# A change to a kernel

A Trainium2 kernel in raw Bass. Each change is traced through the code before it is run; then its result is given, and at the end why.

## The inputs

From the reference program:

~~~python
D_MODEL = 1024
BATCH = 1
SEQ = 256
DEPTH = 1
DEC_BATCH = 1
DEC_SEQ = 512
PAST_LEN = 128
D_REC = 512
N_REC_HEADS = 8
REC_HEAD = D_REC // N_REC_HEADS
CONV_W = 4
CONV_LEFT = 2
LRU_C = 8.0
D_SGU = 512
N_SGU_HEADS = 8
SGU_HEAD = D_SGU // N_SGU_HEADS
CHUNK = 128
D_MIX = D_REC + D_SGU
D_IN = 2 * D_REC + 2 * D_SGU
N_GROUPS = 4
N_EXP_PER_GROUP = 4
N_EXPERTS = N_GROUPS * N_EXP_PER_GROUP
TOP_K = 2
D_EXPERT = 512
D_PLE = 256
EPS = 1e-6
kernel_name = "hymba_style_rglru_sgu_hiermoe_encoder"
~~~

The reference program's inputs, by name, type and shape:

~~~text
x_prompt: float32 [1, 256, 1024]
x_sample: float32 [1, 512, 1024]
p_prompt: float32 [1, 1, 256, 256]
p_sample: float32 [1, 1, 512, 256]
g_mix: float32 [1, 1024]
w_in: float32 [1, 1024, 2048]
conv_w: float32 [1, 4, 512]
conv_b: float32 [1, 512]
lru_w_a: float32 [1, 2, 8, 64, 64]
lru_b_a: float32 [1, 2, 512]
lru_w_x: float32 [1, 2, 8, 64, 64]
lru_b_x: float32 [1, 2, 512]
lru_lambda: float32 [1, 2, 512]
sgu_ln_g: float32 [1, 512]
sgu_ln_b: float32 [1, 512]
sgu_w_s: float32 [1, 8, 128, 128]
sgu_b_s: float32 [1, 8, 128]
g_rec_out: float32 [1, 512]
g_sgu_out: float32 [1, 512]
w_out: float32 [1, 1024, 1024]
g_ffn: float32 [1, 1024]
w_router_group: float32 [1, 1024, 4]
b_router_group: float32 [1, 4]
w_router_expert: float32 [1, 1024, 16]
b_router_expert: float32 [1, 16]
w_exp_gate: float32 [1, 16, 1024, 512]
w_exp_up: float32 [1, 16, 1024, 512]
w_exp_down: float32 [1, 16, 512, 1024]
g_ple: float32 [1, 1024]
w_ple_gate: float32 [1, 1024, 1024]
w_ple_proj: float32 [1, 256, 1024]
g_final: float32 [1024]
~~~

## The kernel

This version passes the check below. Parts that the changes do not touch are left out, as marked.

~~~python
from contextlib import ExitStack
import concourse.bass as bass
from concourse import mybir
F32 = mybir.dt.float32
F32R = mybir.dt.float32r
BF16 = mybir.dt.bfloat16
I32 = mybir.dt.int32
ALU = mybir.AluOpType
ACT = mybir.ActivationFunctionType
AX = mybir.AxisListType
P = 128
D = 1024
KD = D // P
NPROMPT, NSAMPLE = 256, 512
NTOK = NPROMPT + NSAMPLE
NT = NTOK // P
# ... lines 17 to 21 left out
NG, NEG = 4, 4
NE = NG * NEG
DE = 512
F4 = DE // P
DPLE = 256
EPS = 1e-6
CAP = 160
CAP2 = CAP - P
# ... lines 30 to 39 left out
def hybrid_encoder_kernel(nc, x_prompt, x_sample, p_prompt, p_sample, g_mix, w_in, conv_w, conv_b, lru_w_a,
                          lru_b_a, lru_w_x, lru_b_x, lru_lambda, sgu_ln_g, sgu_ln_b, sgu_w_s, sgu_b_s,
                          g_rec_out, g_sgu_out, w_out, g_ffn, w_router_group, b_router_group,
                          w_router_expert, b_router_expert, w_exp_gate, w_exp_up, w_exp_down, g_ple,
# ... lines 44 to 49 left out
    with ExitStack() as ctx:
        def sb(name, shape, dt=F32):
            return ctx.enter_context(nc.sbuf_tensor(name, shape, dt))
        def sem(name):
            return ctx.enter_context(nc.semaphore(name))
# ... lines 55 to 62 left out
        regT, regTR = region("regT", [P, KD * NTOK])
# ... lines 64 to 67 left out
        def slot3(s):
            return ring[:, s, :].rearrange("p (k n) -> p k n", k=KD)
# ... lines 70 to 74 left out
        nT_hi = regTR[:, :].rearrange("p (i k t) -> p k i t", i=NT, k=KD)
        nT_lo = hR[:, :, :].rearrange("p i (k t) -> p k i t", k=KD)
# ... lines 77 to 81 left out
        n3T_hi, n3T_lo = (regTR[:, 0:4 * D].rearrange("p (b a k t) -> p b a k t", b=2, a=2, k=KD)[:, :, a] for a in range(2))
        yg_buf = [regT[:, 4 * D:5 * D], regT[:, 5 * D:6 * D], regX[:, NT * DPLE:NT * DPLE + D],
                  wsT[:, :, :].rearrange("p h t -> p (h t)")]
        n2T_buf = regR[:, 0:2 * D].rearrange("p (b k t) -> p b k t", b=2, k=KD)
# ... lines 86 to 91 left out
        ident = sb("ident", [P, P])
# ... lines 93 to 100 left out
        wr = sb("wr", [P, KD, NG + NE])
        br = sb("br", [P, NG + NE])
# ... lines 103 to 112 left out
        idsi = sb("idsi", [P, NE + 1], I32)
        idsi2 = sb("idsi2", [CAP2, NE + 1], I32)
        idsf = sb("idsf", [P, 2, NE])
# ... lines 116 to 133 left out
        moe = {}
        at = 0
        for b in range(2):
            moe["xg", b] = regT[:, at:at + D]
            moe["y", b] = regN[:, at:at + D]
            at += D
        for b in range(2):
            moe["xg2", b] = regT[0:CAP2, at:at + D]
            moe["y2", b] = regN[0:CAP2, at:at + D]
            at += D
        for b in range(2):
            moe["xT", b] = (regT if b == 0 else regN)[:, at:at + KD * CAP].rearrange("p (k s) -> p k s", k=KD)
        p_tm = early[:, 2048:2048 + NT * DPLE].rearrange("p (i d) -> p i d", i=NT)
        pT = regX[:, 0:NT * DPLE].rearrange("p (k t) -> p k t", k=2)
# ... lines 148 to 155 left out
        spare = at + KD * CAP
# ... lines 157 to 165 left out
        bank = [ctx.enter_context(nc.psum_tensor(f"bank{b}", [P, 512], F32)) for b in range(8)]
# ... lines 167 to 171 left out
        filled = sem("filled")
        act_drained = sem("act_drained")
        dve_drained = sem("dve_drained")
        act_seq, dve_seq, pool_seq = sem("act_seq"), sem("dve_seq"), sem("pool_seq")
# ... lines 176 to 187 left out
        lo_ready = {u: sem(f"lo_ready_{u}") for u in SPLIT}
        nT_high, ys_high, rec_high, n3T_high = sem("nT_high"), sem("ys_high"), sem("rec_high"), sem("n3T_high")
        route_max, route_exp, chosen, routed = sem("route_max"), sem("route_exp"), sem("chosen"), sem("routed")
        slots_ready = sem("slots_ready")
        ids_sum, ramp_ready = sem("ids_sum"), sem("ramp_ready")
        turn_go, gather_go = sem("turn_go"), sem("gather_go")
# ... lines 194 to 199 stand in the diff
        down_high_done, down_low_done = sem("down_high_done"), sem("down_low_done")
        ylo_full, yhi_full = sem("ylo_full"), sem("yhi_full")
        tlo_full, thi_full = sem("tlo_full"), sem("thi_full")
        ylo_drained, yhi_drained = sem("ylo_drained"), sem("yhi_drained")
        y_stored = [sem("y_stored0"), sem("y_stored1")]
        yg_in = [sem(f"yg_in{b}") for b in range(NYG)]
        p_in = sem("p_in")
# ... lines 207 to 210 left out
        groups = [(f"nT{i}{j}", "dve") for i in range(NT) for j in range(2)]
        groups += [("par", "dve")]
        groups += [(f"xr{c}{s}", "dve") for c in range(C4) for s in range(2)]
        groups += [(f"wsT{j}", "act") for j in range(2)]
        gates_right = [f"gr{c}{s}" for c in range(C4) for s in range(2)]
        fillers = [["v0", "v1", "v2", "v3"], ["v4", "v5", "u0", "u1"], ["u2", "u3", "u4", "u5"],
                   [f"mix{hh}" for hh in range(NH)] + gates_right]
        for c in range(C4):
            groups += [(f"gate{c}{d}{g}{s}", "act") for d in range(2) for g in range(2) for s in range(2)]
            groups += [(x, "dve" if x[:3] == "mix" else "act") for x in fillers[c]]
        ys_order = [(c, s) for s in range(2) for c in range(C4)]
        groups += [(f"ysT{c}{s}", "dve") for c, s in ys_order]
# ... lines 223 to 239 stand in the diff
            seen[who] += 1
            drain_count[name] = seen[who]
        NGROUP = len(groups)
        late = [(f"pp{i}{j}", "act") for i in range(NT - 2) for j in range(2)]
        for i in range(NT + 1):
            if i < NT:
# ... lines 246 to 250 left out
        for n, (name, who) in enumerate(late):
            number[name] = NGROUP + n
            seen[who] += 1
            drain_count[name] = seen[who]
        allgroups = groups + late
        drainer = dict(allgroups)
        def ps(name):
            return bank[number[name] % 8]
        def wait_full(eng, name):
            eng.wait_ge(filled, number[name] + 1)
        def wait_drained(eng, name):
            eng.wait_ge(act_drained if drainer[name] == "act" else dve_drained, drain_count[name])
        def wait_bank(pe, name):
            n = number[name]
            if n >= 8 and not NGROUP <= n < NGROUP + 8:
                wait_drained(pe, allgroups[n - 8][0])
# ... lines 267 to 290 left out
        glog = tiny(NT * NG).rearrange("p (i n) -> p i n", i=NT)
        elog = tiny(NT * NE).rearrange("p (n e) -> p n e", e=NEG)
        gmax, gidx, gsum = tiny(NT), tiny(NT), tiny(NT)
        gsh, gexp, gone, gcand = (tiny(NT * NG).rearrange("p (i n) -> p i n", i=NT) for _ in range(4))
        el2, one1, one2, ecand = (tiny(NT * NE).rearrange("p (n e) -> p n e", e=NEG) for _ in range(4))
        m1g, m2g, e_idx = tiny(NT * NG), tiny(NT * NG), tiny(NT * NG)
# ... lines 297 to 299 left out
        oh1, oh2, chose, prefix, rank, slotm, lt = (w.rearrange("p (i e) -> p i e", i=NT) for w in work[:7])
# ... lines 301 to 308 left out
        T_NUM, T_EXP, T_COUNT = 0, 1, 16
# ... lines 310 to 316 left out
        def split_high(act, unit, loads=16):
            lo, hi = SPLIT[unit]
            act.wait_ge(ring_in[lo], loads)
            for q in range(4):
                c = slice(q * QW, (q + 1) * QW)
                nc.scalar.activation(ringR[:, hi, c], ring[:, lo, c], ACT.Copy).then_inc(hi_ready[unit], 1)
# ... lines 323 to 328 left out
        def both_parts(unit):
            return tuple(ringR[:, s, :].rearrange("p (k n) -> p k n", k=KD) for s in reversed(SPLIT[unit]))
        before = {0: 2, 1: 1, 2: 1, 3: 1, 4: 1, 5: 0}
        block = ctx.enter_context(nc.Block())
        @block.sync
        def _(sp):
# ... lines 335 to 348 left out
            for g, src in enumerate((lru_w_a, lru_w_x)):
# ... lines 350 to 359 left out
            sp.dma_start(wr[:, :, 0:NG], w_router_group.rearrange("(k p) n -> p k n", p=P)).then_inc(wr_in, 16)
            sp.dma_start(wr[:, :, NG:], w_router_expert.rearrange("(k p) n -> p k n", p=P)).then_inc(wr_in, 16)
            sp.dma_start(br[:, 0:NG], b_router_group[0].partition_broadcast(P)).then_inc(wr_in, 16)
            sp.dma_start(br[:, NG:], b_router_expert[0].partition_broadcast(P)).then_inc(wr_in, 16)
# ... lines 364 to 377 left out
            for i in range(NT):
                sp.dma_start(p_tm[:, i, :], token_rows(p_prompt, p_sample, i)).then_inc(p_in, 16)
            for j, (s, last) in enumerate(((3, "v5"), (0, "u5"))):
# ... lines 381 to 385 left out
            def load_weights(s, src, e, waits):
                for sm, value in waits:
                    sp.wait_ge(sm, value)
                w = src[bass.ds(e, 1), :, :].rearrange("a r n -> (a r) n")
                dst = ring[:, s, :].rearrange("p (k n) -> p k n", k=F4) if src is w_exp_down else slot3(s)
                sp.dma_start(dst, w.rearrange("(k p) n -> p k n", p=P)).then_inc(ring_in[s], 16)
            def load_expert(par, e, waits):
                for s, src, wait in zip(moe_slots(par), (w_exp_gate, w_exp_up, w_exp_down), waits):
                    load_weights(s, src, e, wait)
            full = lambda name: (filled, number[name] + 1)
            load_weights(3, w_exp_down, 0, [full(f"out{NT - 1}0r")])
# ... lines 397 to 403 stand in the diff
                    done = 2 * i + par - 1
                    gu, down = [(gu_full, 2 * done)], [(yhi_full, done), (thi_full, done)]
                    load_expert(par, 2 * i + par, (gu, gu, down))
            sp.wait_ge(routed, 1)
            more = sp.value_load(table[0:1, T_NUM:T_NUM + 1], min_val=0, max_val=MAX_OVER)
            with sp.If(more > 0):
                with sp.Fori(0, more) as j:
                    e = sp.value_load(table[0:1, bass.ds(j + T_EXP, 1)], min_val=0, max_val=NE - 1)
# ... lines 412 to 417 left out
            for a, s in enumerate((1, 2)):
# ... lines 419 to 428 left out
        def _(pool):
            nc.gpsimd.memset(wbd, 0.0).then_inc(consts, 1)
            nc.gpsimd.memset(zeros[:], 0.0).then_inc(consts, 1)
            nc.gpsimd.memset(ident[:], 0.0).then_inc(consts, 1)
            nc.gpsimd.memset(tri[:], 1.0).then_inc(consts, 1)
            pool.wait_ge(consts, 4)
            nc.gpsimd.affine_select(out=ident[:], in_=ident[:], compare_op=ALU.not_equal, fill=1.0, base=0,
# ... lines 436 to 459 left out
            def norm_rstd(k, tiles=range(NT)):
                for i in tiles:
# ... lines 462 to 477 left out
            norm_rstd(1)
            pool.wait_ge(n2_stored, 16 * NT)
            def gather(par, ids, ids2, count):
                def rows(n):
                    nc.gpsimd.indirect_dma_start(moe["xg", par][0:n, :], None, n2_dram,
# ... lines 483 to 489 stand in the diff
                    return
                with pool.If(count < FEW + 1):
                    rows(FEW)
                with pool.Else():
                    rows(P)
                with pool.If(count < P + 1):
                    further_rows(NO_ROWS)
                with pool.Else():
                    further_rows(CAP2)
            def count_of(r):
                return pool.value_load(table[0:1, bass.ds(r + T_COUNT, 1)], min_val=0, max_val=NTOK)
            pool.wait_ge(ids_ready, 2)
            pool.sem_inc(gather_go, 1)
            for r in range(2):
                gather(r, idsi[:, r:r + 1], idsi2[:, r:r + 1], None)
            pool.wait_ge(routed, 1)
            for r in range(2, NE + 1):
                count = count_of(r)
                pool.wait_ge(t_full, 3 * (r - 1))
                gather(r % 2, idsi[:, r:r + 1], idsi2[:, r:r + 1], count)
            more = pool.value_load(table[0:1, T_NUM:T_NUM + 1], min_val=0, max_val=MAX_OVER)
            with pool.If(more > 0):
                with pool.Fori(0, more) as j:
                    count = count_of(NE + j)
                    pool.wait_ge(t_full, 3 * (NE + 1 + j))
                    pool.wait_ge(ids_ready, 2 * (j + 2))
                    pool.sem_inc(gather_go, 1)
                    gather(0, overi[:, 0:1], overi[0:CAP2, 1:2], count)
# ... lines 518 to 523 left out
            for i in range(NT):
                for a in range(2):
# ... lines 526 to 528 left out
                    nc.gpsimd.indirect_dma_start(yg(n), None, y_dram,
                                                 bass.IndirectOffsetOnAxis(ap=slots[:, a, i:i + 1], axis=0)).then_inc(yg_in[n % NYG], 16)
# ... lines 531 to 539 left out
        def _(pe):
            pe.wait_ge(consts, 16)
            def transposes(name, parts):
                wait_bank(pe, name)
                at = 0
                for src, n in parts:
                    q = nc.tensor.transpose(ps(name)[:src.shape[1], at:at + n], src, ident[0:n, 0:n])
                    at += n
                q.then_inc(filled, 1)
            def product(name, out, pairs):
                wait_bank(pe, name)
                for k, (a, b) in enumerate(pairs):
                    q = nc.tensor.matmul(out, a, b, start=(k == 0), stop=(k == len(pairs) - 1))
                q.then_inc(filled, 1)
            def product3(name, out, terms, quarters=None):
                wait_bank(pe, name)
                passes = [(a[i], b[j]) for a, b in terms for i, j in ((0, 0), (0, 1), (1, 0))]
                for n, (a, b) in enumerate(passes):
# ... lines 558 to 565 left out
            def norm_transposes(prefix, k, tiles=range(NT)):
                for i in tiles:
# ... lines 568 to 576 left out
            def channel_major(unit, c, s):
# ... lines 578 to 580 left out
                product3(name, ps(name)[:, 0:n], [([x[:, k, c * P:(c + 1) * P] for x in w], n_cols(k, t0 // P, n // P)) for k in range(KD)],
# ... lines 582 to 588 left out
            def filler(name):
                if name[0] in "vu":
                    i, w = int(name[1]), both_parts(name[0])
                    pe.wait_ge(lo_ready[name[0]], 4)
                    product3(name, ps(name)[:, :], [(n_tile(k, i), [x[:, k, :] for x in w]) for k in range(KD)])
                elif name[:3] == "mix":
# ... lines 595 to 598 left out
                    product(name, ps(name)[:, 0:NT * HD].rearrange("p (i c) -> p i c", i=NT),
# ... lines 600 to 603 left out
            for c in range(C4):
# ... lines 605 to 607 left out
                for d in range(2):
                    for g in range(2):
                        w = wbd[:, ((d * 2 + g) * C4 + c) * P:((d * 2 + g) * C4 + c + 1) * P]
                        for s, (t0, n) in enumerate(SEGS):
                            name = f"gate{c}{d}{g}{s}"
                            product(name, ps(name)[:, 0:n], [(w, xc[:, c, t0:t0 + n])])
                for name in fillers[c]:
                    filler(name)
            for c, s in ys_order:
                tiles = ((0, 1, 2, 3), (4, 5))[s]
                if c == 0:
                    pe.wait_ge(us_scaled, tiles[-1] + 1)
                transposes(f"ysT{c}{s}", [(u_tm[:, i, c * P:(c + 1) * P], P) for i in tiles])
            def out_product(i, j, g):
# ... lines 622 to 624 left out
                product3(name, ps(name)[:, :], [([x[:, c, i * P:(i + 1) * P] for x in src], [x[:, row + c, :] for x in w]) for c in range(C4)])
            pe.wait_ge(lo_ready["wo0"], 4)
            for g, i in first_half:
# ... lines 628 to 635 left out
                for t in range(NT):
                    for c in range(C4):
                        q = nc.tensor.matmul(ps("ssq")[:, t:t + 1], gr[:, c, t * P:(t + 1) * P], ones[:, 0:1],
                                             start=(c == 0), stop=(c == C4 - 1))
                q.then_inc(filled, 1)
                pe.wait_ge(rec_g, C4)
            pe.wait_ge(lo_ready["wo1"], 4)
            pe.wait_ge(wr_in, 16 * 4)
            for i in range(NT + 2):
# ... lines 645 to 662 stand in the diff
                out = ps("rank")[:, i * NE:(i + 1) * NE]
                parts = [(onesb, t) for t in range(i)] + ([(tri, i)] if i < NT else [])
# ... lines 665 to 672 stand in the diff
                for out, part in ((bank[5][:, 0:2 * NE], slice(0, P)), (bank[5][0:CAP2, 2 * NE:4 * NE], slice(P, CAP))):
                    for n, (a, t) in enumerate(pairs):
                        q = nc.tensor.matmul(out, place_of[a][:, t, part], named[a][:, t, :, :].rearrange("p e u -> p (e u)"),
                                             start=(n == 0), stop=(n == len(pairs) - 1))
                q.then_inc(ids_full, 1)
            def over_ids(j):
                pe.wait_ge(onehot_ready, j + 5)
                for t in range(NT):
                    nc.tensor.matmul(bank[5][:, 0:2], onehot[:, t, 0:P], tokid[:, t, :], start=(t == 0), stop=(t == NT - 1))
                for t in range(NT):
                    q = nc.tensor.matmul(bank[5][0:CAP2, 2:4], onehot[:, t, P:CAP], tokid[:, t, :], start=(t == 0), stop=(t == NT - 1))
                q.then_inc(ids_full, 1)
            def turn(part, par, t_at):
                if not (isinstance(t_at, int) and t_at == 0 and part == 0):
                    pe.wait_ge(t_drained, 3 * t_at + part)
                    pe.sem_inc(turn_go, 1)
                for a in range(4 if part < 2 else KD):
                    if part < 2:
                        k = 4 * part + a
# ... lines 692 to 697 stand in the diff
                half, col = f // 2, (f % 2) * 256
                for b, s in ((2 * half, sg), (2 * half + 1, su)):
                    for k in range(KD):
                        q = nc.tensor.matmul(bank[b][:, col:col + n], slot3(s)[:, k, f * P:(f + 1) * P], moe["xT", par][:, k, 0:n],
                                             start=(k == 0), stop=(k == KD - 1))
                return q
# ... lines 704 to 711 left out
            def by_size(count, body, sizes=CLASSES):
# ... lines 713 to 716 left out
                with pe.If(count < low[-1] + 1):
                    by_size(count, body, low)
                with pe.Else():
                    by_size(count, body, sizes[len(low):])
            def one_round(r, par, loads, prev_hidden, turn_next):
                count = pe.value_load(table[0:1, bass.ds(r + T_COUNT, 1)], min_val=0, max_val=NTOK)
                sg, su, sd = moe_slots(par)
                pe.wait_ge(t_drained, 3 * (turn_next[1] if turn_next else r + 1))
                pe.wait_ge(ring_in[sg], loads[0])
                pe.wait_ge(ring_in[su], loads[1])
                for half in range(2):
                    if prev_hidden is not None:
                        pe.wait_ge(hid_done, 2 * prev_hidden + half + 1)
                    def body(n, half=half):
                        hidden(2 * half, par, n)
                        hidden(2 * half + 1, par, n).then_inc(gu_full, 1)
                    by_size(count, body)
# ... lines 734 to 739 stand in the diff
                pe.wait_ge(down_low_done, 8 * (r + 1))
                if prev_hidden is not None:
                    pe.wait_ge(ylo_drained, 2 * r)
                    pe.wait_ge(yhi_drained, 2 * r)
                for half in range(2):
                    pe.wait_ge(hid_done, 2 * r + half + 1)
                    for j in range(2):
                        q = down(bank[6 + j], par, 0, P, j, (2 * half, 2 * half + 1))
                        if half == 1:
                            q.then_inc((ylo_full, yhi_full)[j], 1)
                    if half == 0 and turn_next:
                        turn(2, 1 - par, turn_next[1])
                if turn_next:
                    pe.wait_ge(t_drained, 3 * (r + 2))
                with pe.If(count < P + 1):
                    pe.sem_inc(tlo_full, 1)
                    pe.sem_inc(thi_full, 1)
                with pe.Else():
# ... lines 758 to 771 stand in the diff
            with pe.Fori(1, NE // 2) as i:
                main_round(i, 0, False)
                main_round(i, 1, False)
            more = pe.value_load(table[0:1, T_NUM:T_NUM + 1], min_val=0, max_val=MAX_OVER)
            with pe.If(more > 0):
                with pe.Fori(0, more) as j:
# ... lines 778 to 784 stand in the diff
                    one_round(NE + j, 0, [16 * (before[s] + 1 + NE // 2 + j) for s in moe_slots(0)], NE - 1 + j, None)
            pe.wait_ge(ylo_drained, 2 * (NE + more))
# ... lines 787 to 793 stand in the diff
                    name = f"pp{i}{j}"
                    product(name, ps(name)[:, :], [(pT[:, k, i * P:(i + 1) * P], ring[:, 3, k * D + j * 512:k * D + (j + 1) * 512]) for k in range(2)])
            for i in range(NT - 2):
                embed(i)
            for i in range(NT + 1):
                if i < NT:
# ... lines 800 to 802 left out
                if i >= 1:
                    for j in range(2):
                        wait_drained(pe, f"n3T{i - 1}{j}")
                    for j in range(2):
# ... lines 807 to 809 left out
                        product3(name, ps(name)[:, :], [([n3T_hi[:, b, k, :], n3T_lo[:, b, k, :]], [x[:, k, :] for x in both_parts(f"pg{j}")]) for k in range(KD)])
        @block.scalar
        def _(act):
# ... lines 813 to 816 left out
            def drain(name, out, func=ACT.Identity, view=None, **kw):
                wait_full(act, name)
                nc.scalar.activation(out, ps(name)[:, 0:out.free_size()] if view is None else view, func, **kw).then_inc(act_drained, 1)
            def high_nT(i):
                for j in range(2):
                    name = f"nT{i}{j}"
                    wait_full(act, name)
                    nc.scalar.activation(nT_hi[:, 4 * j:4 * j + 4, i, :], ps(name)[:, :].rearrange("p (k t) -> p k t", k=4),
                                         ACT.Copy).then_inc(nT_high, 1)
# ... lines 826 to 835 left out
            for j in range(2):
                name = f"wsT{j}"
                drain(name, wsT[:, 4 * j:4 * j + 4, :], view=ps(name)[:, :].rearrange("p (h t) -> p h t", h=4))
            split_high(act, "u")
            def fill(name):
                if name[0] == "v":
                    drain(name, v_tm[:, int(name[1]), :], ACT.Gelu_apprx_tanh)
                elif name[0] == "u":
                    drain(name, u_tm[:, int(name[1]), :], ACT.Gelu_apprx_tanh)
                elif name[:2] == "gr":
                    t0, n = SEGS[int(name[3])]
                    wait_full(act, "mix7")
                    drain(name, gr[:, int(name[2]), t0:t0 + n], ACT.Gelu_apprx_tanh)
            for c in range(C4):
# ... lines 850 to 853 left out
                for d in range(2):
                    col = d * C4 + c
                    for g, dst in enumerate((TR[d], TI[d])):
                        for s, (t0, n) in enumerate(SEGS):
                            drain(f"gate{c}{d}{g}{s}", dst[:, t0:t0 + n], ACT.Tanh, scale=0.5, bias=hb[:, g * 8 + col:g * 8 + col + 1])
# ... lines 859 to 884 left out
            for c, s in ys_order:
# ... lines 886 to 888 left out
                nc.scalar.activation(ys_hi[:, c, t0:t0 + n], ps(name)[:, 0:n], ACT.Copy,
# ... lines 890 to 892 left out
                nc.scalar.activation(gr[:, c, :], xc[:, c, :], ACT.Square).then_inc(rec_sq, 1)
            for c in range(C4):
                nc.scalar.activation(xc_hi[:, c, :], xc[:, c, :], ACT.Copy, scale=chan[:, G_REC + c:G_REC + c + 1]).then_inc(rec_high, 1)
            act.dma_start(gB[:], g_ffn[0].partition_broadcast(P)).then_inc(gB_in, 16)
            split_high(act, "wo1", 32)
            wait_full(act, "ssq")
# ... lines 899 to 921 stand in the diff
                    act.wait_ge(hid_done, 2 * r - 1 + half)
                nc.scalar.activation(silu[:, 2 * half:2 * half + 2, :],
                                     bank[2 * half][:, :].rearrange("p (f s) -> p f s", f=2)[:, :, 0:CAP], ACT.Silu).then_inc(silu_done, 1)
            def hid_high_half(r, half):
                act.wait_ge(hid_raw, 2 * r + half + 1)
                nc.scalar.activation(hid_hi[:, 2 * half:2 * half + 2, :], hid[:, 2 * half:2 * half + 2, :], ACT.Copy).then_inc(hid_high, 1)
            def down_high(par, loads):
                act.wait_ge(ring_in[moe_slots(par)[2]], loads)
                for f in range(F4):
                    for j in range(2):
                        nc.scalar.activation(down_hi[f][j], down_part(par, f, j), ACT.Copy).then_inc(down_high_done, 1)
            def y_out(r, par, first, store_count):
                count = act.value_load(table[0:1, bass.ds(r + T_COUNT, 1)], min_val=0, max_val=NTOK)
# ... lines 935 to 937 left out
                nc.scalar.activation(moe["y", par][:, 512:D], bank[7][:, :], ACT.Copy).then_inc(yhi_drained, 1)
                act.wait_ge(thi_full, r + 1)
                nc.scalar.activation(moe["y2", par][:, 512:D], bank[5][0:CAP2, :], ACT.Copy).then_inc(yhi_drained, 1)
# ... lines 941 to 943 left out
                with act.If(count < FEW + 1):
                    act.dma_start(y_dram[bass.ds(r * CAP, FEW), :], moe["y", par][0:FEW, :]).then_inc(y_stored[par], 16)
                with act.Else():
                    act.dma_start(y_dram[bass.ds(r * CAP, P), :], moe["y", par]).then_inc(y_stored[par], 16)
                with act.If(count < P + 1):
                    act.dma_start(y_dram[bass.ds(r * CAP + P, NO_ROWS), :], moe["y2", par][0:NO_ROWS, :]).then_inc(y_stored[par], 16)
                with act.Else():
                    act.dma_start(y_dram[bass.ds(r * CAP + P, CAP2), :], moe["y2", par]).then_inc(y_stored[par], 16)
            def main_round(i, par, first):
                r = 2 * i + par
                down_high(par, 16 * (before[moe_slots(par)[2]] + 1 + i))
                silu_half(r, 0, first)
                turned(0, 1 - par, r + 1)
                hid_high_half(r, 0)
                silu_half(r, 1, first)
                hid_high_half(r, 1)
# ... lines 960 to 970 stand in the diff
            with act.Fori(1, NE // 2) as i:
                main_round(i, 0, False)
                main_round(i, 1, False)
            more = act.value_load(table[0:1, T_NUM:T_NUM + 1], min_val=0, max_val=MAX_OVER)
            with act.If(more > 0):
                with act.Fori(0, more) as j:
                    for part in range(3):
                        turned(part, 0, NE + 1 + j)
# ... lines 979 to 984 left out
            def take_embed(i):
                for j in range(2):
                    drain(f"pp{i}{j}", pp_sb[2 * i + j])
# ... lines 988 to 997 left out
            for i in range(-2, NT + 1):
                if 0 <= i < NT:
                    for j in range(2):
                        name = f"n3T{i}{j}"
                        wait_full(act, name)
                        nc.scalar.activation(n3T_hi[:, i % 2, 4 * j:4 * j + 4, :], ps(name)[:, :].rearrange("p (k t) -> p k t", k=4),
                                             ACT.Copy).then_inc(n3T_high, 1)
# ... lines 1005 to 1012 left out
                for j in range(2):
# ... lines 1014 to 1018 left out
                    nc.scalar.activation(sig[:, n % 2, :], ps(name)[:, :], ACT.Sigmoid).then_inc(act_drained, 1)
                sumsq(i - 1, fsum[:, i - 1:i], h_ready, 2 * i, fin_sumsq)
        @block.vector
        def _(dve):
# ... lines 1023 to 1025 left out
            def drain(name, make):
                wait_full(dve, name)
                make(ps(name)).then_inc(dve_drained, 1)
# ... lines 1029 to 1033 left out
            def low_nT(i):
                for j in range(2):
                    dve.wait_ge(nT_high, 2 * i + j + 1)
                    drain(f"nT{i}{j}", lambda b: V.tensor_tensor(nT_lo[:, 4 * j:4 * j + 4, i, :], b[:, :].rearrange("p (k t) -> p k t", k=4),
# ... lines 1038 to 1045 left out
            drain("par", lambda b: V.tensor_copy(chan[:, :], b[:, 0:NPAR]))
# ... lines 1047 to 1050 left out
            for c in range(C4):
# ... lines 1052 to 1065 left out
                for s, (t0, n) in enumerate(SEGS):
                    name = f"xr{c}{s}"
                    wait_full(dve, name)
                    x = ps(name)
# ... lines 1070 to 1087 left out
            def take_mix(hh):
# ... lines 1089 to 1092 left out
                drain(name, lambda b: V.scalar_tensor_tensor(out=uu, in0=b[:, 0:NT * HD].rearrange("p (i c) -> p i c", i=NT),
# ... lines 1094 to 1126 left out
            for at, (c, s) in enumerate(ys_order):
                t0, n = ((0, 512), (512, 256))[s]
                dve.wait_ge(ys_high, at + 1)
                drain(f"ysT{c}{s}", lambda b: V.scalar_tensor_tensor(out=ys_lo[:, c, t0:t0 + n], in0=b[:, 0:n], scalar=chan[:, G_SGU + c:G_SGU + c + 1],
# ... lines 1131 to 1139 left out
            def add_out(i, j, g):
                hs = h[:, i, j * 512:(j + 1) * 512]
                name = f"out{i}{j}{g}"
                if g == "r":
                    drain(name, lambda b: V.scalar_tensor_tensor(out=hs, in0=b[:, :], scalar=rrstd[:, i:i + 1], in1=hs, op0=ALU.mult, op1=ALU.add))
                else:
                    drain(name, lambda b: V.tensor_tensor(hs, b[:, :], hs, ALU.add))
                dve.wait_ge(dve_drained, drain_count[name])
            for n, (g, i) in enumerate(first_half):
                if g == "ssq":
                    drain("ssq", lambda b: V.tensor_copy(rsum, b[:, 0:NT]))
# ... lines 1151 to 1158 left out
            def take_n2T(i):
                drain(f"n2T{i}0", lambda b: V.tensor_copy(n2T_buf[:, i % 2, 0:4, :], b[:, :].rearrange("p (k t) -> p k t", k=4)))
            def take_logits(i):
                wait_full(dve, f"route{i}")
                post(V.tensor_tensor(glog[:, i, :], ps(f"route{i}")[:, 0:NG], br[:, 0:NG], ALU.add))
                drain(f"route{i}", lambda b: V.tensor_tensor(elog[:, i * NG:(i + 1) * NG, :].rearrange("p g e -> p (g e)"), b[:, NG:NG + NE],
                                                             br[:, NG:], ALU.add))
            for i in range(NT):
                add_out(i, 1, "s")
                if i >= 1:
                    normalise(1, i - 1, 2, NT + i - 1, rstd)
                add_out(i, 1, "r")
                if i >= 1:
# ... lines 1172 to 1182 stand in the diff
            experts = [P, NT * NG, NEG]
            gi, gim = (x[:, 0:4].unsqueeze(1).to_broadcast(groups4) for x in (iota, iota4))
            ei, eim = (x[:, 0:4].unsqueeze(1).to_broadcast(experts) for x in (iota, iota4))
            def first_max(x, mx, idx, onehot, cand, index, index_less, size):
                wide = lambda a: a.unsqueeze(2).to_broadcast(size)
                return [lambda: V.tensor_reduce(mx, x, AX.X, ALU.max),
# ... lines 1189 to 1202 left out
            o4 = lambda oh: oh.rearrange("p i (g e) -> p (i g) e", g=NG)
# ... lines 1204 to 1208 left out
            for a, oh in enumerate((oh1, oh2)):
# ... lines 1210 to 1217 left out
            wait_full(dve, "rank")
            ranks = ps("rank")[:, 0:NT * NE].rearrange("p (i e) -> p i e", i=NT)
# ... lines 1220 to 1225 left out
                                place[a].unsqueeze(2).to_broadcast([P, NT, CAP]), ALU.is_equal).then_inc(onehot_ready, 1)
            link(V.scalar_tensor_tensor(out=pick, in0=ranks, scalar=1.0, in1=chose, op0=ALU.add, op1=ALU.mult))
            post(V.tensor_scalar(rankm[:, 0:NE, :], pick.rearrange("p i e -> p e i"), -1.0, None, ALU.add))
            link(V.tensor_copy(rank, ranks))
            V.tensor_copy(nexp, ps("rank")[:, NT * NE:(NT + 1) * NE]).then_inc(dve_drained, 1)
            dve.wait_ge(ids_full, 1)
# ... lines 1232 to 1239 stand in the diff
                V.tensor_tensor(onehot, ramp.unsqueeze(1).to_broadcast([P, NT, CAP]),
                                rankm[:, bass.ds(e, 1), :].rearrange("p a i -> p (a i)").unsqueeze(2).to_broadcast([P, NT, CAP]),
                                ALU.is_equal).then_inc(onehot_ready, 1)
# ... lines 1243 to 1248 stand in the diff
                V.tensor_copy(overi[:, 0:1], overf[:, 0:1]).then_inc(ids_ready, 1)
                V.tensor_copy(overi[0:CAP2, 1:2], overf[0:CAP2, 1:2]).then_inc(ids_ready, 1)
            for b in range(4):
                post(V.memset(bank[b][:, :].rearrange("p (f s) -> p f s", f=2)[:, :, CLASSES[0]:CAP], 0.0))
            post(V.memset(bank[5][0:CAP2, 4 * NE:], 0.0))
            post(V.memset(table[:], 0))
            post(V.memset(idsi[:, NE:NE + 1], 0))
            post(V.memset(idsi2[:, NE:NE + 1], 0))
            post(V.memset(base, 1.0))
            for q in range(4):
                (post if q < 3 else link)(V.tensor_scalar(oq[:, q, :], nexp, float(CAP * (q + 1)), None, ALU.is_gt))
# ... lines 1260 to 1287 left out
            link(V.tensor_scalar(lt, rank, float(CAP), None, ALU.is_lt))
# ... lines 1289 to 1293 left out
            link(V.tensor_tensor(slotm, slotm, rank, ALU.add))
            for a, oh in enumerate((oh1, oh2)):
# ... lines 1296 to 1299 left out
            def hid_half(r, half):
                dve.wait_ge(silu_done, 2 * r + half + 1)
                V.tensor_tensor(hid[:, 2 * half:2 * half + 2, :], silu[:, 2 * half:2 * half + 2, :],
                                bank[2 * half + 1][:, :].rearrange("p (f s) -> p f s", f=2)[:, :, 0:CAP], ALU.mult).then_inc(hid_raw, 1)
# ... lines 1304 to 1311 left out
            def y_out(r, par, store_count):
# ... lines 1313 to 1315 left out
                V.tensor_copy(moe["y", par][:, 0:512], bank[6][:, :]).then_inc(ylo_drained, 1)
                dve.wait_ge(tlo_full, r + 1)
                V.tensor_copy(moe["y2", par][:, 0:512], bank[4][0:CAP2, :]).then_inc(ylo_drained, 1)
# ... lines 1319 to 1329 left out
                    main_round(i, par)
            more = dve.value_load(table[0:1, T_NUM:T_NUM + 1], min_val=0, max_val=MAX_OVER)
            with dve.If(more > 0):
                with dve.Fori(0, more) as j:
                    e = dve.value_load(table[0:1, bass.ds(j + T_EXP, 1)], min_val=0, max_val=NE - 1)
                    dve.wait_ge(ids_full, j + 1)
# ... lines 1336 to 1342 stand in the diff
                    y_out(NE + j, 0, 32 * (NE // 2 + j))
            def final_norm(i):
                dve.wait_ge(fin_rstd, i + 1)
                dve.wait_ge(gF_in, 16)
                V.scalar_tensor_tensor(out=ntok[:, i, :], in0=h[:, i, :], scalar=frstd[:, i:i + 1], in1=gF,
                                       op0=ALU.mult, op1=ALU.mult).then_inc(fin_norm, 1)
            split_low(dve, V, "pg0")
            for i in range(-2, NT + 1):
                if 0 <= i < NT:
                    for j in range(2):
                        dve.wait_ge(n3T_high, 2 * i + j + 1)
                        drain(f"n3T{i}{j}", lambda b: V.tensor_tensor(n3T_lo[:, i % 2, 4 * j:4 * j + 4, :], b[:, :].rearrange("p (k t) -> p k t", k=4),
# ... lines 1355 to 1359 left out
                for t in added_at(i):
                    for a, wt in enumerate((wt1, wt2)):
# ... lines 1362 to 1380 left out
_INS = ["x_prompt", "x_sample", "p_prompt", "p_sample", "g_mix", "w_in", "conv_w", "conv_b", "lru_w_a", "lru_b_a",
        "lru_w_x", "lru_b_x", "lru_lambda", "sgu_ln_g", "sgu_ln_b", "sgu_w_s", "sgu_b_s", "g_rec_out", "g_sgu_out",
        "w_out", "g_ffn", "w_router_group", "b_router_group", "w_router_expert", "b_router_expert", "w_exp_gate",
        "w_exp_up", "w_exp_down", "g_ple", "w_ple_gate", "w_ple_proj", "g_final"]
_SQUEEZE = {"x_prompt": 1, "x_sample": 1, "p_prompt": 2, "p_sample": 2, "w_in": 1, "conv_w": 1, "lru_w_a": 1,
            "lru_b_a": 1, "lru_w_x": 1, "lru_b_x": 1, "lru_lambda": 1, "sgu_w_s": 1, "sgu_b_s": 1, "w_out": 1,
            "w_router_group": 1, "w_router_expert": 1, "w_exp_gate": 1, "w_exp_up": 1, "w_exp_down": 1,
# ... lines 1388 to 1405 left out
~~~

## The check

Each version is built for the chip and then run in the instruction-level simulator with its race detector on. The run must end, and the outputs must be finite and agree with the reference within bounds. A version can fail by a data race, a semaphore race, a deadlock, NaN or inf, wrong values, a read of memory that it has not written, or a refusal by the build. The simulator fills memory that was never written with NaN and refuses most reads of bytes that still belong to an earlier tile. The race detector takes semaphore waits and drains, with what follows from them, as order. Queue order serves between TensorE's matmuls and transposes, except in the row-tile case below; on another engine it does not order a compute instruction's write after an earlier compute instruction's read, whatever the distance. It also counts as data races, when nothing orders them, two engines on one PSUM bank and 32-partition quadrant, reads included; two matmuls from different row tiles of one tiling mode into one bank and quadrant; and two Pool instructions in which different Q7 cores both read or both write the same 16 partitions, the cores being counted from each operand's start partition. A wait on an engine's compute instruction covers its earlier compute instructions. Most reads of SBUF or PSUM bytes last written under another tensor's name are refused, padding included.

## Change 1, to the kernel above

~~~diff
--- before.py
+++ after.py
@@ -194,6 +194,7 @@
         last_over, store_go = sem("last_over"), sem("store_go")
         onehot_ready, ids_full, ids_ready = sem("onehot_ready"), sem("ids_full"), sem("ids_ready")
         gathered = [sem("gathered0"), sem("gathered1")]
+        further = [sem("further0"), sem("further1")]
         t_full, t_drained = sem("t_full"), sem("t_drained")
         gu_full, silu_done, hid_done = sem("gu_full"), sem("silu_done"), sem("hid_done")
         hid_raw, hid_high = sem("hid_raw"), sem("hid_high")
@@ -223,17 +224,17 @@
         first_half = [("s", i) for i in range(4)] + [("ssq", 0)] + [("r", i) for i in range(4)]
         first_half += [(g, i) for i in range(4, NT) for g in "sr"]
         groups += [("ssq" if g == "ssq" else f"out{i}0{g}", "dve") for g, i in first_half]
-        pT_groups = [(f"pT{k}{s}", "act" if s else "dve") for k in range(2) for s in range(2)]
+        pT_groups = [(f"pT{k}{s}", "act") for k in range(2) for s in range(2)]
         for i in range(NT + 2):
             if i < NT:
                 groups += [(f"out{i}1{g}", "dve") for g in "sr"]
             if i == NT:
-                groups += pT_groups
+                groups += [(f"route{i - 2}", "dve")]
             if 1 <= i <= NT:
                 groups += [(f"n2T{i - 1}{j}", "act" if j else "dve") for j in range(2)]
-            if i >= 2:
+            if i >= 2 and i != NT:
                 groups += [(f"route{i - 2}", "dve")]
-        groups += [("rank", "dve")]
+        groups += pT_groups + [("rank", "dve")]
         number = {name: n for n, (name, _) in enumerate(groups)}
         drain_count, seen = {}, {"act": 0, "dve": 0}
         for name, who in groups:
@@ -397,7 +398,7 @@
             load_weights(4, w_exp_gate, 1, [])
             load_weights(1, w_exp_gate, 0, [full(f"out{NT - 1}1r")])
             load_weights(2, w_exp_up, 0, [])
-            load_weights(5, w_exp_up, 1, [full("pT11"), (gathered[0], 32), (gathered[1], 32)])
+            load_weights(5, w_exp_up, 1, [full("pT11"), (gathered[0], 16), (gathered[1], 16), (further[0], 16), (further[1], 16)])
             load_weights(0, w_exp_down, 1, [])
             with sp.Fori(1, NE // 2) as i:
                 for par in range(2):
@@ -483,7 +484,7 @@
                                                  bass.IndirectOffsetOnAxis(ap=ids[0:n, :], axis=0)).then_inc(gathered[par], 16)
                 def further_rows(n):
                     nc.gpsimd.indirect_dma_start(moe["xg2", par][0:n, :], None, n2_dram,
-                                                 bass.IndirectOffsetOnAxis(ap=ids2[0:n, :], axis=0)).then_inc(gathered[par], 16)
+                                                 bass.IndirectOffsetOnAxis(ap=ids2[0:n, :], axis=0)).then_inc(further[par], 16)
                 if count is None:
                     rows(P)
                     further_rows(CAP2)
@@ -645,18 +646,21 @@
                 if i < NT:
                     for g in "sr":
                         out_product(i, 1, g)
+                def route(t):
+                    for j in range(2):
+                        wait_drained(pe, f"n2T{t}{j}")
+                    name = f"route{t}"
+                    product(name, ps(name)[:, 0:NG + NE], [(n2T_buf[:, t % 2, k, :], wr[:, k, :]) for k in range(KD)])
                 if i == NT:
-                    pe.wait_ge(p_in, 16 * NT)
-                    for k in range(2):
-                        for s, tiles in enumerate(((0, 1, 2, 3), (4, 5))):
-                            transposes(f"pT{k}{s}", [(p_tm[:, t, k * P:(k + 1) * P], P) for t in tiles])
+                    route(i - 2)
                 if 1 <= i <= NT:
                     norm_transposes("n2T", 1, [i - 1])
-                if i >= 2:
-                    for j in range(2):
-                        wait_drained(pe, f"n2T{i - 2}{j}")
-                    name = f"route{i - 2}"
-                    product(name, ps(name)[:, 0:NG + NE], [(n2T_buf[:, i % 2, k, :], wr[:, k, :]) for k in range(KD)])
+                if i >= 2 and i != NT:
+                    route(i - 2)
+            pe.wait_ge(p_in, 16 * NT)
+            for k in range(2):
+                for s, tiles in enumerate(((0, 1, 2, 3), (4, 5))):
+                    transposes(f"pT{k}{s}", [(p_tm[:, t, k * P:(k + 1) * P], P) for t in tiles])
             pe.wait_ge(chosen, 1)
             wait_bank(pe, "rank")
             for i in range(NT + 1):
@@ -665,8 +669,6 @@
                 for n, (w, t) in enumerate(parts):
                     q = nc.tensor.matmul(out, w[:], choseb[:, t * NE:(t + 1) * NE], start=(n == 0), stop=(n == len(parts) - 1))
             q.then_inc(filled, 1)
-            wait_drained(pe, "rank")
-            wait_drained(pe, f"n2T{NT - 1}1")
             def all_ids():
                 pe.wait_ge(onehot_ready, 4)
                 pairs = [(a, t) for a in range(2) for t in range(NT)]
@@ -692,6 +694,15 @@
                         q = nc.tensor.transpose(bank[4][:, a * P:(a + 1) * P], moe["xg", par][:, k * P:(k + 1) * P], ident[:])
                     else:
                         q = nc.tensor.transpose(bank[4][:, a * CAP2:(a + 1) * CAP2], moe["xg2", par][:, a * P:(a + 1) * P], ident[0:CAP2, 0:CAP2])
+                q.then_inc(t_full, 1)
+            def first_turn(part):
+                b = bank[(4, 6, 7)[part]]
+                for a in range(4 if part < 2 else KD):
+                    if part < 2:
+                        k = 4 * part + a
+                        q = nc.tensor.transpose(b[:, a * P:(a + 1) * P], moe["xg", 0][:, k * P:(k + 1) * P], ident[:])
+                    else:
+                        q = nc.tensor.transpose(b[:, a * CAP2:(a + 1) * CAP2], moe["xg2", 0][:, a * P:(a + 1) * P], ident[0:CAP2, 0:CAP2])
                 q.then_inc(t_full, 1)
             def hidden(f, par, n):
                 sg, su, _ = moe_slots(par)
@@ -734,6 +745,7 @@
                     if turn_next:
                         if half == 0:
                             pe.wait_ge(gathered[1 - par], turn_next[2])
+                            pe.wait_ge(further[1 - par], turn_next[2])
                             if prev_hidden is not None:
                                 pe.wait_ge(ylo_drained, 2 * r)
                         turn(half, 1 - par, turn_next[1])
@@ -758,14 +770,18 @@
                     down(bank[4], par, P, CAP2, 0, range(F4)).then_inc(tlo_full, 1)
                     down(bank[5], par, P, CAP2, 1, range(F4)).then_inc(thi_full, 1)
             all_ids()
-            pe.wait_ge(gathered[0], 32)
-            for part in range(3):
-                turn(part, 0, 0)
+            wait_drained(pe, "pT11")
+            wait_drained(pe, "rank")
+            pe.wait_ge(gathered[0], 16)
+            for part in range(2):
+                first_turn(part)
+            pe.wait_ge(further[0], 16)
+            first_turn(2)
             pe.wait_ge(routed, 1)
             def main_round(i, par, first):
                 r = 2 * i + par
                 loads = [16 * (before[s] + 1 + i) for s in moe_slots(par)]
-                count = 32 * (i + 1) if par == 0 else 32 * (i + 2)
+                count = 16 * (i + 1) if par == 0 else 16 * (i + 2)
                 one_round(r, par, loads, None if first else r - 1, (None, r + 1, count))
             main_round(0, 0, True)
             main_round(0, 1, False)
@@ -778,7 +794,8 @@
                     pe.wait_ge(ylo_drained, 2 * (NE + j))
                     pe.wait_ge(yhi_drained, 2 * (NE + j))
                     over_ids(j)
-                    pe.wait_ge(gathered[0], 32 * (NE // 2 + 2 + j))
+                    pe.wait_ge(gathered[0], 16 * (NE // 2 + 2 + j))
+                    pe.wait_ge(further[0], 16 * (NE // 2 + 2 + j))
                     for part in range(3):
                         turn(part, 0, NE + 1 + j)
                     pe.wait_ge(t_drained, 3 * (NE + 2 + j))
@@ -787,7 +804,8 @@
             pe.wait_ge(yhi_drained, 2 * (NE + more))
             pe.wait_ge(t_drained, 3 * (NE + 1 + more))
             pe.wait_ge(ids_ready, 2 * (1 + more))
-            pe.wait_ge(gathered[1], 32 * (NE // 2))
+            pe.wait_ge(gathered[1], 16 * (NE // 2))
+            pe.wait_ge(further[1], 16 * (NE // 2))
             pe.wait_ge(ring_in[3], 16 * (1 + NE // 2 + more + 1))
             def embed(i):
                 for j in range(2):
@@ -899,23 +917,23 @@
             for i in range(NT + 1):
                 if i < NT:
                     sumsq(i, ssum[:, NT + i:NT + i + 1], dve_drained, drain_count[f"out{i}1r"])
-                if i == NT:
-                    for k in range(2):
-                        drain(f"pT{k}1", pT[:, k, 512:768])
                 if i >= 1:
                     act.wait_ge(norm_done, NT + i)
                     act.dma_start(n2_dram[(i - 1) * P:i * P, :], ntok[:, i - 1, :]).then_inc(n2_stored, 16)
                     name = f"n2T{i - 1}1"
                     drain(name, n2T_buf[:, (i - 1) % 2, 4:8, :], view=ps(name)[:, :].rearrange("p (k t) -> p k t", k=4))
             act.dma_start(gB[:], g_ple[0].partition_broadcast(P)).then_inc(gB_in, 16)
-            def turned(part, par, t_at):
+            for k in range(2):
+                drain(f"pT{k}0", pT[:, k, 0:512])
+                drain(f"pT{k}1", pT[:, k, 512:768])
+            def turned(part, par, t_at, b=bank[4]):
                 act.wait_ge(t_full, 3 * t_at + part + 1)
                 if part < 2:
                     nc.scalar.activation(moe["xT", par][:, 4 * part:4 * part + 4, 0:P],
-                                         bank[4][:, :].rearrange("p (k s) -> p k s", k=4), ACT.Copy).then_inc(t_drained, 1)
+                                         b[:, :].rearrange("p (k s) -> p k s", k=4), ACT.Copy).then_inc(t_drained, 1)
                 else:
                     nc.scalar.activation(moe["xT", par][:, :, P:CAP],
-                                         bank[4][:, 0:KD * CAP2].rearrange("p (k s) -> p k s", k=KD), ACT.Copy).then_inc(t_drained, 1)
+                                         b[:, 0:KD * CAP2].rearrange("p (k s) -> p k s", k=KD), ACT.Copy).then_inc(t_drained, 1)
             def silu_half(r, half, first):
                 act.wait_ge(gu_full, 2 * r + half + 1)
                 if not first:
@@ -960,11 +978,11 @@
                 turned(1, 1 - par, r + 1)
                 turned(2, 1 - par, r + 1)
                 y_out(r, par, first, None if isinstance(i, int) else 32 * i)
-            for part in range(3):
-                turned(part, 0, 0)
             act.wait_ge(route_max, 1)
             nc.scalar.activation(gexp, gsh, ACT.Exp).then_inc(route_exp, 1)
             nc.scalar.activation(xe, m2, ACT.Exp).then_inc(route_exp, 1)
+            for part in range(3):
+                turned(part, 0, 0, bank[(4, 6, 7)[part]])
             act.wait_ge(slots_ready, 1)
             main_round(0, 0, True)
             main_round(0, 1, False)
@@ -1172,11 +1190,9 @@
                     take_n2T(i - 1)
                 if i >= 2:
                     take_logits(i - 2)
-            for k in range(2):
-                drain(f"pT{k}0", lambda b, k=k: V.tensor_copy(pT[:, k, 0:512], b[:, :]))
             normalise(1, NT - 1, 2, 2 * NT - 1, rstd)
+            take_logits(NT - 2)
             take_n2T(NT - 1)
-            take_logits(NT - 2)
             take_logits(NT - 1)
             dve.wait_ge(dve_drained, drain_count[f"route{NT - 1}"])
             groups4 = [P, NT, NG]
@@ -1232,8 +1248,9 @@
             V.tensor_reduce(idsf[:, 0, :], bank[5][:, 0:2 * NE].rearrange("p (e u) -> p e u", u=2), AX.X, ALU.add).then_inc(ids_sum, 1)
             V.tensor_reduce(idsf[0:CAP2, 1, :], bank[5][0:CAP2, 2 * NE:4 * NE].rearrange("p (e u) -> p e u", u=2),
                             AX.X, ALU.add).then_inc(ids_sum, 1)
+            dve.wait_ge(ids_sum, 1)
+            V.tensor_copy(idsi[:, 0:NE], idsf[:, 0, :]).then_inc(ids_ready, 1)
             dve.wait_ge(ids_sum, 2)
-            V.tensor_copy(idsi[:, 0:NE], idsf[:, 0, :]).then_inc(ids_ready, 1)
             V.tensor_copy(idsi2[:, 0:NE], idsf[0:CAP2, 1, :]).then_inc(ids_ready, 1)
             def make_onehot(j, e, ramp):
                 dve.wait_ge(ids_full, j + 1)
@@ -1243,6 +1260,7 @@
             def take_ids(j, gathered_before):
                 dve.wait_ge(ids_full, j + 2)
                 dve.wait_ge(gathered[0], gathered_before)
+                dve.wait_ge(further[0], gathered_before)
                 V.tensor_reduce(overf[:, 0:1], bank[5][:, 0:2], AX.X, ALU.add).then_inc(ids_sum, 1)
                 V.tensor_reduce(overf[0:CAP2, 1:2], bank[5][0:CAP2, 2:4], AX.X, ALU.add).then_inc(ids_sum, 1)
                 dve.wait_ge(ids_sum, 2 * (j + 2))
@@ -1336,7 +1354,7 @@
                     V.tensor_scalar(iota_o, iota[:], offs[:, bass.ds(j, 1)], None, ALU.add).then_inc(ramp_ready, 1)
                     dve.wait_ge(ramp_ready, j + 1)
                     make_onehot(j, e, iota_o)
-                    take_ids(j, 32 * (NE // 2 + 1 + j))
+                    take_ids(j, 16 * (NE // 2 + 1 + j))
                     split_down(NE + j, 0)
                     hid_half(NE + j, 0)
                     hid_half(NE + j, 1)
~~~

### Trace

**Step 1. Hunks in order.**
- `further` adds two semaphores.
- The `groups` list moves: `pT*` goes to the end before `rank`, all drained by "act"; `route4` moves ahead of `n2T50`. PSUM banks shift.
- The SP load into slot 5 waits `gathered` 16 and `further` 16 each.
- `further_rows` increments `further[par]`.
- PE gets `route(t)`; the pT transposes follow the loop.
- PE loses two `wait_drained` calls before `all_ids`.
- `first_turn` uses banks 4, 6, 7.
- `one_round`, `main_round`, overflow and tail waits are split into two semaphores of 16.
- ACT drains all four pT groups; `turned` takes a bank; the Exps move before the first `turned` calls.
- DVE loses the pT0 drains, takes `route4` earlier, and waits `ids_sum` 1 before `idsi`.
- `take_ids` and its call get the new counts.

**Step 2. Group numbers.** nT 12, par 1, xr 8, wsT 2 make 23. Gates 32 and fillers 4+4+4+16 bring 83. ysT 8 makes 91, and `first_half` 4+1+4+4 makes 104. From 104: out01 104-105; i=1 106-109; i=2 110-114; i=3 115-119; i=4 120-124; i=5 125-129 (`n2T40` 127, `n2T41` 128, `route3` 129). In the new code i=6 gives `route4` 130, `n2T50` 131, `n2T51` 132; i=7 gives `route5` 133; then `pT00` 134, `pT01` 135, `pT10` 136, `pT11` 137, `rank` 138. The total is unchanged at 139.
Banks modulo 8: `route4` 2, `n2T50` 3, `n2T51` 4, `route5` 5, `pT00` 6, `pT01` 7, `pT10` 0, `pT11` 1, `rank` 2. `first_turn` on 4, 6, 7 after `wait_drained(pe, "pT11")` agrees with this numbering.

**Step 3. Is `route4` ahead of `n2T50` consistent on all engines?** PE: `route(i - 2)`, then `norm_transposes("n2T", 1, [i - 1])`. DVE: `take_logits(NT - 2)`, then `take_n2T(NT - 1)`, then `take_logits(NT - 1)`. The list agrees. `n2T_buf[:, t % 2]` is buffer 0 for t=4 and buffer 1 for t=5, and buffer 1 was last read by `route3`, earlier on PE. DVE's write follows the transposes it waits for, which follow `route3` on PE.

**Step 4. Does `all_ids` in bank 5 still find it free?** Bank 5 held `route5`, drained by DVE. `pe.wait_ge(onehot_ready, 4)` needs DVE increments issued after that drain, and DVE waited `dve_drained` for `route5` itself. The removed waits covered `rank` and `n2T51`; `n2T51` is already waited for in `route(5)`.

**Step 5. Banks 4, 6, 7 in `first_turn`.** Bank 4 held `n2T51`, waited for in `route(5)`. Banks 6 and 7 held `pT00` and `pT01`, drained by ACT before `pT11`, which PE waits for. Both `turned` and `first_turn` name `(4, 6, 7)[part]`. These are ordered.

**Step 6. Who else touches banks 0 and 1 next?** DVE, before PE's `hidden`:
`for b in range(4): post(V.memset(bank[b][:, :].rearrange("p (f s) -> p f s", f=2)[:, :, CLASSES[0]:CAP], 0.0))`.
Previously banks 0, 1, 2 held `route4`, `route5`, `rank`, all drained by DVE. Bank 3 held ACT's `pT01` (131), whose drain preceded `n2T51`'s, waited for by PE before `route5`, hence before `rank`. Now banks 0 and 1 hold `pT10` and `pT11`, read by ACT through `drain(f"pT{k}0", pT[:, k, 0:512])` and `drain(f"pT{k}1", ...)` with k=1. Does anything order those reads before the memset?

**Step 7. Chains from ACT to DVE.** Between the pT drains and the end of the rounds ACT signals only through `act_drained`, `route_exp` and, later, `t_drained` and the round semaphores.
- `act_drained`: PE's pT waits are for 126 to 129, and `rank` waits for `route4`. The wait for `pT11` stands after `all_ids()`, whose last matmul increments `ids_full`. So DVE's `dve.wait_ge(ids_full, 1)` carries nothing about `pT10` or `pT11`.
- `filled` for `rank` shows that PE filled pT, not that ACT read it.
- `route_exp`: some DVE routing lines are left out. In the passing version ACT ran `turned(part, 0, 0)` before the Exps. Those need `t_full`, which needs `gathered[0]`, which needs `ids_ready` 2 from DVE. A DVE wait on `route_exp` before `ids_ready` would have deadlocked that version, so none stands there. From `ids_ready` to the memsets the lines are printed: only definitions lie between.
- `ids_sum` is DVE's own. Pool's last link with ACT before `gather` is `n2_stored`, incremented by DMAs issued before the pT drains.

No chain remains in the printed lines. Whether a left-out DVE line waits directly on `act_drained` cannot be seen; the old layout gave no need for one.

**Step 8. Do the accesses conflict?** `pT10` fills 512 columns and `pT11` 256. ACT reads bank 0 columns 0 to 511 and bank 1 columns 0 to 255; DVE writes columns `CLASSES[0]` to 159 of each 256-column half, all partitions. The bytes overlap; even disjoint columns would conflict, since the Trainium skill's PSUM page says two engines on one bank and quadrant collide, regardless of address. Likely timing puts ACT first, but that is not an order.

**Step 9. Split counts.** `gathered[0]` gets 16 for r=0,2,…,16, nine in all; `gathered[1]` gets eight. `main_round(0, 0)` waits `gathered[1]` 16, which r=1 supplies; `main_round(0, 1)` waits `gathered[0]` 32, r=2. At i=4 the values are 80 and 96; at i=7 128 and 144. The overflow wait 16·(10+j) and `take_ids` 16·(9+j) fit. Each semaphore has one DMA per gather, so 16 means that DMA landed, as the Trainium skill's DMA page requires of a full increment.

**Step 10. Deadlock and the rest.** `route_max` comes from DVE without needing the first turns, so moving the Exps earlier adds no cycle. `idsi` waits `ids_sum` 1, the first reduce on one in-order engine; Pool still waits for both copies. `first_turn` omits `turn_go` increments; no printed line waits on it. Slot 5 keeps `full("pT11")`, so the later p_tm reads are covered.

**Step 11. Finding.** The forecast is an unordered pair on PSUM banks 0 and 1: ACT's reads for `pT10`/`pT11` against DVE's memsets. It is independent of routing data and comes before the expert rounds. No other fault was found; the remaining doubt is an unseen DVE wait.

Verdict before the run: it fails with a data race (chance of passing: 10 in 100).

### Result

The version failed with a data race.

~~~text
PsumBankConflict: PSUM bank conflict (core 0): DVE WRITE(bank0) and the earlier Activation READ(bank0) both use PSUM bank 0, partitions 0-31, and nothing orders them: the earlier instruction is Activation instruction #166 and engine DVE is only synchronized with Activation instructions through #162.
Prior Instruction I-4604 : ACT Activation wait:S[filled]>=137 out=[dt.float32@regX_59_set+768:[[3072, 128], [1, 512]]] in=[dt.float32@bank0_set:[[512, 128], [1, 512]], 0, 1, 0] func=ActivationFunctionType.Identity  update:S[act_drained]++1
Current Instruction I-5863 : DVE Memset out=[dt.float32@bank0_set+128:[[512, 128], [256, 2], [1, 32]]] mode=Const constant=0  update:S[dve_seq]++1
~~~

## Trying a fix

Steps 6 to 8 found this. The earlier instruction, waiting for `filled` 137, is ACT's `pT10` drain (group 136, bank 0); the current one is DVE's first memset. DVE's knowledge ends at ACT #162, four before #166. DVE must wait for `pT11`, which also covers bank 1.

~~~diff
--- before.py
+++ after.py
@@ -1267,4 +1267,5 @@
                 V.tensor_copy(overi[:, 0:1], overf[:, 0:1]).then_inc(ids_ready, 1)
                 V.tensor_copy(overi[0:CAP2, 1:2], overf[0:CAP2, 1:2]).then_inc(ids_ready, 1)
+            dve.wait_ge(act_drained, drain_count["pT11"])
             for b in range(4):
                 post(V.memset(bank[b][:, :].rearrange("p (f s) -> p f s", f=2)[:, :, CLASSES[0]:CAP], 0.0))
~~~

The wait covers ACT's last pT drain and its earlier ones, so the reads of banks 0 and 1 precede the memsets. ACT reaches those drains before `route_max`, and PE fills them before `rank`, so no cycle arises. Later `act_drained` increments follow the counted ones. The `ids_sum` waits still cover the `nexp` copy despite the moved `rank` wait. Unprinted lines in the expert rounds keep some risk of a hidden fault. Chance of passing: 88 in 100.

The patched version passed the check.

The run confirms that DVE's wait for ACT's last pT drain orders both bank reads before the memsets, and that no second fault stops the check; the patched version was not run on a chip. The patch cures the fault and keeps the whole change. DVE can no longer start these memsets beside the pT drains. By the printed code, moving PE's `wait_drained(pe, "pT11")` above `all_ids()` would carry the same order to DVE through `ids_full`; that was not run. The separate hunks were not tested alone.

## Why change 1 failed

The deciding rule is in the message and the check: two engines on one bank and quadrant need an order. The Trainium skill's PSUM page says a ScalarE read against a VectorE write there raises `PSUM_COLLISION` with wrong data when they coincide, so a chip is exposed too. Before the change, banks 0 and 1 held `route4` and `route5`, which DVE drained itself.

The trace in hindsight. The forecast was right. Step 7 decided it, by following every chain from ACT to DVE after step 2 had placed `pT10` and `pT11` in banks 0 and 1.

The recount gives 139 groups, `pT10` at 136, `rank` at 138, and nine and eight increments on the two `gathered` semaphores before overflow.

The result settles the doubt about "an unseen DVE wait": none orders the read at #166. Step 10 rested on left-out lines where it took `route_max` as independent of the first turns, and its "no printed line waits on it" leaves the same doubt for `turn_go`. The patched version keeps both and passes, so neither is a fault in the check.

To carry over. When PSUM groups are renumbered or given another draining engine, list the last accesses, reads included, to every bank that later code uses outside the group scheme, such as in a memset. Where another engine made such an access in the same quadrants, find the wait, or the chain of waits, that brings its completion to the engine that uses the bank next.
